# Two layers of feed-forward, mixer and memory phases with normalized residuals

A Trainium2 kernel in Tile, and a series of changes to it. Each change is traced through the code, then its result is given.

The kernel keeps the residual `x` in SBUF as four token blocks of 128 rows and runs the phases `ff1`, `mix`, `mem` and `ff2` for two layers. Each phase normalizes `x` in `pre_norm`, transposes it on TensorE into the high and low parts `hh` and `hlo`, multiplies by streamed weight blocks, and ends in `token_out`, which normalizes the result and adds it back to `x`. ScalarE sums squares through `accum_out`, VectorE does the elementwise work, and GpSimd raises the mean to the power -0.5. A modelled clock (`Clock`) runs generator tasks and so fixes the order in which instructions are issued, while `Slots` hands out shared SBUF tiles and PSUM banks. Data dependences between the issued instructions are tracked by the framework, which places the semaphores.

## The inputs

The reference program's inputs, by name, type and shape:

~~~text
x: float32 [1, 512, 1024]
mem: float32 [1, 256, 1024]
ff1_pre_g: float32 [2, 1024]
ff1_w1: float32 [2, 1024, 2816]
ff1_w3: float32 [2, 1024, 2816]
ff1_w2: float32 [2, 2816, 1024]
ff1_post_g: float32 [2, 1024]
mix_pre_g: float32 [2, 1024]
w_in: float32 [2, 1024, 5912]
b_in: float32 [2, 5912]
pool_w: float32 [2, 4, 128, 128]
pool_scale: float32 [2, 512]
cmp_pos_k: float32 [2, 32, 64]
cmp_w1_k: float32 [2, 32, 64, 256]
cmp_w2_k: float32 [2, 256, 64]
cmp_pos_v: float32 [2, 32, 64]
cmp_w1_v: float32 [2, 32, 64, 256]
cmp_w2_v: float32 [2, 256, 64]
gmlp_ln_g: float32 [2, 512]
gmlp_ln_b: float32 [2, 512]
gmlp_ws: float32 [2, 4, 128, 128]
gmlp_bs: float32 [2, 4, 128]
w_br_pool: float32 [2, 512, 1024]
w_br_nsa: float32 [2, 512, 1024]
w_br_gmlp: float32 [2, 512, 1024]
w_mix_out: float32 [2, 1024, 1024]
mix_post_g: float32 [2, 1024]
mem_pre_g: float32 [2, 1024]
mem_kv_g: float32 [2, 1024]
mem_wq: float32 [2, 1024, 1024]
mem_wk: float32 [2, 1024, 1024]
mem_wv: float32 [2, 1024, 1024]
mem_wo: float32 [2, 1024, 1024]
mem_post_g: float32 [2, 1024]
ff2_pre_g: float32 [2, 1024]
ff2_w1: float32 [2, 1024, 2816]
ff2_w3: float32 [2, 1024, 2816]
ff2_w2: float32 [2, 2816, 1024]
ff2_post_g: float32 [2, 1024]
~~~

## The kernel

This version passes the check below. Parts that the changes do not touch are left out, as marked.

~~~python
import heapq
import numpy as np
import concourse.bacc as bacc
import concourse.bass as bass
import concourse.tile as tile
from concourse import mybir
from concourse.bass_utils import run_bass_kernel_spmd
F32 = mybir.dt.float32
F32R = mybir.dt.float32r
BF = mybir.dt.bfloat16
AF = mybir.ActivationFunctionType
OP = mybir.AluOpType
AX = mybir.AxisListType
L, S, D, FF, MEM = 2, 512, 1024, 2816, 256
KD = D // 128
NT = S // 128
NF = FF // 128
EPS = 1e-6
NEG = -1e30
GC = 0.7978845608028654
GA = 0.044715
WINDOWS = (2, 4, 8, 16)
MARGIN = 3.0
GATES = 3
PHASES = ("ff1", "mix", "mem", "ff2")
DEPTH = L
FC = {"kc": 0, "vc": 1, "ks": 2, "kw": 3, "q": 4, "u": 8, "a": 12, "mg": 16}
GAIN = {"ff1_pre": 0, "ff1_post": 1, "mix_pre": 2, "mix_post": 3,
        "mem_pre": 4, "mem_post": 5, "ff2_pre": 6, "ff2_post": 7}
def feature_columns():
    cols = [np.arange(1024, 1152), np.arange(1152, 1280), np.arange(1280, 1408), np.arange(1536, 1664)]
    for c in range(4):
        cols.append(np.concatenate([512 + 64 * c + np.arange(64), 512 + 64 * (c + 4) + np.arange(64)]))
    for c in range(4):
        cols.append(1816 + 128 * c + np.arange(128))
    for c in range(4):
        cols.append(128 * c + np.arange(128))
    for c in range(24):
        cols.append(2840 + 128 * c + np.arange(128))
    return cols
def pack(inp):
# ... lines 42 to 46 left out
    def stationary(w, n):
        k = w.shape[1] // 128
        return c(w.reshape(L, k, 128, n, 128).transpose(0, 3, 2, 1, 4).reshape(L, n, 128, k * 128))
    def moving(w):
        k = w.shape[1] // 256
        return c(w.reshape(L, k, 2, 128, 2, 512).transpose(0, 4, 1, 3, 2, 5).reshape(L, 2, k, 128, 1024))
    for f in ("ff1", "ff2"):
        o[f + "_w1"] = stationary(a[f + "_w1"], NF)
        o[f + "_w3"] = stationary(a[f + "_w3"], NF)
# ... lines 56 to 58 left out
    o["wf"] = stationary(a["w_in"][:, :, allc], len(cols))
    o["bcol"] = c(a["b_in"][:, allc].reshape(L, len(cols), 128).transpose(0, 2, 1))
    t1 = np.concatenate([np.arange(1408, 1536), np.arange(1664, 1792), np.arange(1792, 1816)])
    t2 = np.arange(2328, 2840)
# ... lines 63 to 67 left out
    o["poolw"] = c(a["pool_w"].transpose(0, 2, 1, 3).reshape(L, 128, 512))
    o["pools"] = c(a["pool_scale"].reshape(L, 4, 128).transpose(0, 2, 1))
    o["cpos"] = c(np.stack([a["cmp_pos_" + s].reshape(L, 16, 128).transpose(0, 2, 1) for s in "kv"], axis=1))
    o["cw1"] = c(np.stack([a["cmp_w1_" + s].reshape(L, 4, 4, 128, 256).transpose(0, 1, 3, 2, 4)
                           .reshape(L, 4, 128, 1024) for s in "kv"], axis=1))
    o["cw2"] = c(np.stack([a["cmp_w2_" + s].reshape(L, 2, 128, 64).transpose(0, 2, 1, 3).reshape(L, 128, 128)
                           for s in "kv"], axis=1))
    o["lng"] = c(a["gmlp_ln_g"])
# ... lines 76 to 78 left out
    def branch(w):
        s = stationary(w, 8)
        return c(s.reshape(L, 4, 2, 128, 512).transpose(0, 1, 3, 2, 4).reshape(L, 4, 128, 1024))
# ... lines 82 to 91 left out
def plan(d):
    items = []
    def add(key, ap, split=True):
        items.append((key, ap, split))
    for l in range(DEPTH):
        for ph in PHASES:
            if ph in ("ff1", "ff2"):
                for i in range(NF):
                    add((l, ph, "w1", i), d[ph + "_w1"][l, i])
                    add((l, ph, "w3", i), d[ph + "_w3"][l, i])
                for h in range(2):
                    for i in range(NF // 2):
                        add((l, ph, "w2", h, i), d[ph + "_w2"][l, h, i])
            elif ph == "mix":
                for i in range(8):
                    add((l, "f", i), d["wf"][l, i])
# ... lines 108 to 116 left out
                def branch(br, name, lead=1):
                    for i in range(8 + lead):
                        if i < 8:
                            add((l, "f", 16 + 8 * br + i), d["wf"][l, 16 + 8 * br + i])
                        if i >= lead and (i - lead) % 2 == 0:
                            add((l, name, (i - lead) // 2), d[name][l, (i - lead) // 2])
                branch(2, "brg", GATES)
# ... lines 124 to 128 left out
                for h in range(2):
                    for i in range(4):
                        add((l, "wmo", h, i), d["wmo"][l, h, i])
            else:
                for i in range(5):
                    add((l, "wq", i), d["wq"][l, i])
# ... lines 135 to 146 left out
    def __init__(self, tiles):
        self.free = [(0.0, i, t) for i, t in enumerate(tiles)]
        self.n = len(self.free)
        self.gone = ()
    def pop(self):
        best = min(range(len(self.free)), key=lambda i: self.free[i][:2])
        return self.free.pop(best)
    def first(self):
        return min(x[0] for x in self.free)
    def put(self, when, *tiles):
        for t in tiles:
            if not any(t is e for e in self.gone):
                self.free.append((when, self.n, t))
                self.n += 1
    def retire(self, tiles):
        self.gone = tiles
        self.free = [x for x in self.free if not any(x[2] is e for e in tiles)]
class Task:
    __slots__ = ("gen", "done")
    def __init__(self, gen):
        self.gen, self.done = gen, False
class Clock:
    LAT = 0.15
    def __init__(self):
        self.pe = self.now = 0.0
        self.free = {"a": 0.0, "v": 0.0, "g": 0.0}
        self.heap = []
        self.seq = 0
        self.inside = False
        self.events = {}
    def op(self, eng, cost):
        t = max(self.free[eng], self.now) + cost
        self.free[eng] = t
        return t + self.LAT
    def product(self, cost):
        self.pe = self.now = max(self.pe, self.now) + cost
    def push(self, when, task):
        heapq.heappush(self.heap, (when, self.seq, task))
        self.seq += 1
    def spawn(self, gen, when=None):
        task = Task(gen)
        self.push(self.now if when is None else when, task)
        return task
    def step(self):
        when, _, task = heapq.heappop(self.heap)
        self.now = when
        self.inside = True
        try:
            w = next(task.gen)
            self.push(max(w, self.now), task)
        except StopIteration:
            task.done = True
        self.inside = False
        self.now = self.pe
    def due(self):
        if not self.inside:
            n = 0
            while self.heap and self.heap[0][0] <= self.pe:
                self.step()
                n += 1
                assert n < 100000
    def wait(self, when):
        assert not self.inside
        while self.heap and self.heap[0][0] <= when:
            self.step()
        self.pe = self.now = max(self.pe, when)
    def finish(self, task):
        assert not self.inside
        while not task.done:
            self.pe = max(self.pe, self.heap[0][0])
            self.step()
    def signal(self, key, when):
        self.events[key] = when
    def reach(self, key):
        n = 0
        while key not in self.events:
            self.step()
            n += 1
            assert n < 100000, key
        self.wait(self.events[key])
    def after(self, *keys, margin=0.0):
        for key in keys:
            while key not in self.events:
                yield self.now + 0.2
            if self.events[key] + margin > self.now:
                yield self.events[key] + margin
    def take(self, slots, keep=0):
        while len(slots.free) <= keep or slots.first() > self.now:
            yield self.now + 0.2 if len(slots.free) <= keep else slots.first()
        return slots.pop()[2]
    def get(self, slots):
        n = 0
        while not slots.free:
            self.step()
            n += 1
            assert n < 100000
        when, _, t = slots.pop()
        self.wait(when)
        return t
class Block:
    __slots__ = ("raw", "hl", "cols", "ready")
class Weights:
    def __init__(self, b, items, raws, hls):
        self.b, self.items, self.raws, self.hls = b, items, Slots(raws), Slots(hls)
        self.blocks = {}
        self.n_dma = self.n_prep = self.n_use = self.ahead = 0
        self.dma = 0.0
    def pump(self, most=3):
        b, ck = self.b, self.b.ck
        while True:
            moved = False
            if most and self.n_dma < len(self.items) and self.raws.free:
                most -= 1
                key, ap, split = self.items[self.n_dma]
# ... lines 261 to 283 left out
    def parts(self, k):
        b, n = self.b, k.cols
        raw, hi, lo = k.raw[:, :n], k.hl[:, 0, :n], k.hl[:, 1, :n]
        yield b.act(hi, raw, AF.Copy)
        r = b.tt(lo, raw, hi.bitcast(F32), OP.subtract)
        self.raws.put(r, k.raw)
        k.raw = None
        k.ready = r
        self.pump()
    def next(self, key):
        assert self.items[self.n_use][0] == key, (self.items[self.n_use][0], key)
        i = self.n_use
        self.n_use += 1
        self.pump()
        assert self.n_prep > i, key
        k = self.blocks.pop(i)
        while k.ready is None:
            self.b.ck.step()
        self.b.ck.wait(k.ready)
        return k
    def release(self, k):
        if k.hl is not None:
            self.hls.put(self.b.ck.now, k.hl)
        else:
            self.raws.put(self.b.ck.now, k.raw)
        self.pump()
def size(ap):
    n = 1
    for s in ap.shape[1:]:
        n *= s
    return n
class Builder:
    def __init__(self, tc, d, out):
        self.tc, self.nc, self.d, self.out = tc, tc.nc, d, out
        self.ck = Clock()
    def act(self, out, src, func, accum_out=None, **kw):
        self.nc.scalar.activation(out, src, func, accum_out=accum_out, **kw)
        return self.ck.op("a", 0.1 + 0.00084 * size(src) + (0.09 if accum_out is not None else 0.0))
    def tt(self, out, a, b, op):
        self.nc.vector.tensor_tensor(out, a, b, op)
        return self.ck.op("v", 0.07 + 0.00105 * size(out))
    def stt(self, out, a, s, b, op0, op1):
        self.nc.vector.scalar_tensor_tensor(out, a, s, b, op0, op1)
        return self.ck.op("v", 0.07 + 0.00105 * size(out))
    def ts(self, out, a, s0, s1=None, op0=OP.mult, op1=None):
        if op1 is None:
            self.nc.vector.tensor_scalar(out, a, s0, None, op0=op0)
        else:
            self.nc.vector.tensor_scalar(out, a, s0, s1, op0=op0, op1=op1)
        return self.ck.op("v", 0.07 + 0.0006 * size(out))
    def mm(self, out, w, x, first, last):
        ck = self.ck
        ck.due()
        self.nc.tensor.matmul(out, w, x, start=first, stop=last)
        n = size(x)
        if w.dtype == F32R:
            ck.product((n if n >= 256 else max(4 * n, 128)) / 2400)
        else:
            ck.product(4 * max(n, 64) / 2400)
    def tr(self, out, src):
        self.nc.tensor.transpose(out, src, self.ident)
        self.ck.product(0.056)
    def mm3(self, out, w, x, first, last):
        (wh, wl), (xh, xl) = w, x
        self.mm(out, wh, xh, first, False)
        self.mm(out, wh, xl, False, False)
        self.mm(out, wl, xh, False, last)
    def split(self, hi, lo, src, scale=None, bias=None):
        if scale is not None:
            yield self.act(hi, src, AF.Copy, scale=scale)
            return self.stt(lo, src, scale, hi.bitcast(F32), OP.mult, OP.subtract)
        if bias is not None:
            yield self.act(hi, src, AF.Identity, bias=bias)
            return self.stt(lo, src, bias, hi.bitcast(F32), OP.add, OP.subtract)
        yield self.act(hi, src, AF.Copy)
        return self.tt(lo, src, hi.bitcast(F32), OP.subtract)
    def row(self, dst, src_row, n, eng=None):
        (eng or self.nc.gpsimd).dma_start(dst, bass.AP(tensor=src_row.tensor, offset=src_row.offset, ap=[[0, 128], [1, n]]))
        self.ck.op("g", 1.0)
    def rstd(self, out, ss, a, b):
        n = out.shape[-1]
        v = self.small.tile([128, 4], F32, name="v", bufs=8)
        yield self.ts(v[:, :n], ss, float(a), float(b), OP.mult, OP.add)
        self.nc.gpsimd.tensor_tensor(out, v[:, :n], self.neghalf[:, :n], OP.pow)
        return self.ck.op("g", 0.46)
    def build(self):
        tc, nc, d, ck = self.tc, self.nc, self.d, self.ck
        with tc.tile_pool(name="fixed", bufs=1) as fixed, \
                tc.tile_pool(name="upper", bufs=1, side="right") as upper, \
                tc.tile_pool(name="small", bufs=4, side="right") as small, \
                tc.tile_pool(name="psum", bufs=1, space=bass.MemoryType.PSUM) as psum, \
                tc.manual_schedule():
            self.small = small
            self.x = upper.tile([128, NT, D], F32, name="x")
            self.hh = fixed.tile([128, KD, S], F32R, name="hh")
            self.hlo = fixed.tile([128, KD, S], F32R, name="hlo")
            raws = [upper.tile([128, 1024], F32, name=f"raw{i}") for i in range(3)]
            wh = [fixed.tile([128, 2, 1024], F32R, name=f"wh{i}") for i in range(4)]
            self.hl = Slots([fixed.tile([128, 2, 512], F32R, name=f"hl{i}") for i in range(12)])
            self.f = Slots([upper.tile([128, 528], F32, name=f"f{i}") for i in range(12)])
            self.ps = Slots([psum.tile([128, 512], F32, name=f"ps{i}") for i in range(8)])
            self.ident = upper.tile([128, 128], F32, name="ident")
            self.junk = upper.tile([128, 512], BF, name="junk")
            self.neghalf = upper.tile([128, 4], F32, name="neghalf")
            self.ssy = upper.tile([128, NT, 2], F32, name="ssy")
            self.ssx = upper.tile([128, NT, 2], F32, name="ssx")
            nc.vector.memset(self.neghalf, -0.5)
            nc.scalar.activation(self.junk[:, :4], self.neghalf, AF.Tanh)
            steps = [(l, ph) for l in range(DEPTH) for ph in PHASES]
            self.ws = Weights(self, plan(d), raws, wh)
            for m in range(2):
                for c in (slice(0, 512), slice(512, 1024)):
                    nc.sync.dma_start(self.x[:, m, c], d["x"][m * 128:(m + 1) * 128, c])
            rows = [ck.get(self.f) for _ in range(2)]
            for h in range(2):
                nc.scalar.dma_start(rows[h][:1, :512], d["gains"][0, GAIN["ff1_pre"], h * 512:(h + 1) * 512])
            self.ws.pump(2)
            nc.sync.dma_start(self.x[:, 2, :], d["x"][256:384])
            self.ws.pump(1)
# ... lines 403 to 407 left out
            ji = j[:, :128].bitcast(mybir.dt.int32)
            nc.gpsimd.iota(ji, pattern=[[1, 128]], base=0, channel_multiplier=-1)
            self.ts(self.ident, ji, 0.0, op0=OP.is_equal)
            self.f.put(2.0, j)
            for h in range(2):
                b = ck.get(self.ps)
                self.mm(b, ones[:1, :128], rows[h][:1, :512], True, True)
                t = self.act(ng[h][:, :512], b, AF.Copy)
                self.ps.put(t, b)
            self.f.put(t, ones, *rows)
            ck.pe = ck.now = 0.0
            ck.free["a"] = 0.0
            norm = self.pre_norms(0, ng)
            def begin(m):
                for h in range(2):
                    t = self.act(self.junk, self.x[:, m, h * 512:(h + 1) * 512], AF.Square,
                                 accum_out=self.ssx[:, m, h:h + 1])
                yield t
                yield from norm(m)
            def prefetch():
                yield 7.5
                self.ws.ahead = 2
                self.ws.pump()
            ck.spawn(prefetch())
            for m in range(NT):
                ck.spawn(begin(m), (3.3, 5.6, 9.5, 12.5)[m])
            for i, (l, ph) in enumerate(steps):
                self.at = i
                self.after = steps[i + 1] if i + 1 < len(steps) else None
                {"ff1": self.ffn, "ff2": self.ffn, "mix": self.mixer, "mem": self.memory}[ph](l, ph)
            while ck.heap:
                ck.step()
    def load_gain(self, l, ph, side, eng=None):
        g = (self.ck.get(self.f), self.ck.get(self.f))
        r = self.d["gains"][l, GAIN[f"{ph}_{side}"]]
        for h in range(2):
            self.row(g[h][:, :512], r[h * 512:(h + 1) * 512], 512, eng)
        return g
    def pre_norms(self, at, ng):
        left = [NT]
        def norm(m):
            yield from self.pre_norm(m, at, ng, left)
        return norm
    def pre_norm(self, m, at, ng, left):
        ck = self.ck
        st = self.small.tile([128, 2], F32, name="st", bufs=6)
        yield self.tt(st[:, 0:1], self.ssx[:, m, 0:1], self.ssx[:, m, 1:2], OP.add)
        yield (yield from self.rstd(st[:, 1:2], st[:, 0:1], 1.0 / D, EPS))
        xn = []
        for h in range(2):
            t = yield from ck.take(self.f)
            r = self.stt(t[:, :512], self.x[:, m, h * 512:(h + 1) * 512], st[:, 1:2], ng[h][:, :512],
                         OP.mult, OP.mult)
            xn.append((t, r))
        left[0] -= 1
        if not left[0]:
            self.f.put(r, *ng)
        last = 0.0
        for h in range(2):
            t, r = xn[h]
            yield r
            b = yield from ck.take(self.ps)
            for c in range(4):
                self.tr(b[:, c * 128:(c + 1) * 128], t[:, c * 128:(c + 1) * 128])
            self.f.put(ck.now + ck.LAT, t)
            yield ck.now + ck.LAT
            bv = b.rearrange("p (c t) -> p c t", c=4)
            s = slice(m * 128, (m + 1) * 128)
            r = yield from self.split(self.hh[:, 4 * h:4 * h + 4, s], self.hlo[:, 4 * h:4 * h + 4, s], bv)
            self.ps.put(r, b)
            last = max(last, r)
        ck.signal(("T", at, m), last)
    def proj(self, blk, bank, n0=0, n1=S):
        for k in range(KD):
            c = slice(k * 128, (k + 1) * 128)
            self.mm3(bank[:, n0:n1], (blk.hl[:, 0, c], blk.hl[:, 1, c]),
                     (self.hh[:, k, n0:n1], self.hlo[:, k, n0:n1]), k == 0, k == KD - 1)
    def project(self, key):
        blk, bank = self.ws.next(key), self.ck.get(self.ps)
        self.proj(blk, bank)
        self.ws.release(blk)
        return bank
# ... lines 490 to 504 left out
    def token_out(self, l, ph, name, lhs, ready, nk, scale, tail):
        nc, ck, ws = self.nc, self.ck, self.ws
        a, b = scale
        pg = self.load_gain(l, ph, "post")
        after = self.after
        norm = self.pre_norms(self.at + 1, self.load_gain(*after, "pre")) if after else None
        ws.ahead = 4
        nb = nk // 2
        tail = min(tail, nb)
        t0 = {}
        left = [2 * NT]
        def products(blk, i, m, bank):
            for kk in range(2):
                k = 2 * i + kk
                c = slice(kk * 512, (kk + 1) * 512)
                lh, ll = lhs(k, m)
                self.mm(bank, lh, blk.hl[:, 0, c], k == 0, False)
                self.mm(bank, lh, blk.hl[:, 1, c], False, False)
                self.mm(bank, ll, blk.hl[:, 0, c], False, k == nk - 1)
        def squares(m, h, bank):
            t = yield from ck.take(self.f)
            r = self.act(self.junk, bank, AF.Square, accum_out=self.ssy[:, m, h:h + 1])
            q = self.tt(t[:, :512], bank, pg[h][:, :512], OP.mult)
            left[0] -= 1
            if not left[0]:
                self.f.put(q, *pg)
            self.ps.put(max(r, q), bank)
            return t, r, q
        def half(m, bank):
            t, r, q = yield from squares(m, 0, bank)
            t0[m] = (t, max(r, q))
        def chain(m, bank):
            t1, r, q = yield from squares(m, 1, bank)
            yield r
            st = self.small.tile([128, 2], F32, name="sty", bufs=6)
            yield self.tt(st[:, 0:1], self.ssy[:, m, 0:1], self.ssy[:, m, 1:2], OP.add)
            yield (yield from self.rstd(st[:, 1:2], st[:, 0:1], a, b))
            xs = [self.x[:, m, h * 512:(h + 1) * 512] for h in range(2)]
            rs = []
            for h, t in enumerate((t0[m][0], t1)):
                r = self.stt(xs[h], t[:, :512], st[:, 1:2], xs[h], OP.mult, OP.add)
                self.f.put(r, t)
                rs.append(r)
            for h in range(2):
                yield rs[h]
                if after:
                    r = self.act(self.junk, xs[h], AF.Square, accum_out=self.ssx[:, m, h:h + 1])
                else:
                    nc.sync.dma_start(self.out[m * 128:(m + 1) * 128, h * 512:(h + 1) * 512], xs[h])
            if after:
                yield r
                yield from norm(m)
        banks = [ck.get(self.ps) for _ in range(NT)]
        for i in range(nb):
            for kk in range(2):
                ck.reach(ready(2 * i + kk))
            blk = ws.next((l,) + name + (0, i))
            for m in range(NT):
                products(blk, i, m, banks[m])
            ws.release(blk)
        for m in range(NT):
            ck.spawn(half(m, banks[m]), ck.now + ck.LAT)
        banks = [ck.get(self.ps) for _ in range(NT)]
        for i in range(nb - tail):
            blk = ws.next((l,) + name + (1, i))
            for m in range(NT):
                products(blk, i, m, banks[m])
            ws.release(blk)
        blks = []
        for m in range(NT):
            for i in range(tail):
                if m == 1:
                    ws.ahead = 2
                if m == 0:
                    blks.append(ws.next((l,) + name + (1, nb - tail + i)))
                blk = blks[i]
                products(blk, nb - tail + i, m, banks[m])
                if m == NT - 1:
                    ws.release(blk)
            ck.spawn(chain(m, banks[m]), ck.now + ck.LAT + (2.0 if m == 2 and after else 0.0))
    def ffn(self, l, ph):
        tc, nc, ck = self.tc, self.nc, self.ck
        with tc.tile_pool(name=f"{ph}{l}", bufs=1) as pool:
            g = [ck.get(self.hl) for _ in range(12)]
            g += [pool.tile([128, 2, 512], F32R, name=f"g{i}") for i in range(NF - 12)]
            def gate(i, a, b):
                t = yield from ck.take(self.f)
                tv = t[:, :512]
                yield self.act(tv, a, AF.Tanh, scale=0.5)
                self.stt(tv, tv, 1.0, a, OP.add, OP.mult)
                r = self.tt(tv, b, tv, OP.mult)
                self.ps.put(r, a, b)
                yield r
                r = yield from self.split(g[i][:, 0, :], g[i][:, 1, :], tv)
                self.f.put(r, t)
                ck.signal(("g", self.at, i), r)
            keys = [(l, ph, w, i) for i in range(2) for w in ("w1", "w3")]
            banks = []
            for bank in self.first_blocks(keys):
                banks.append(bank)
                if len(banks) % 2 == 0:
                    ck.spawn(gate(len(banks) // 2 - 1, *banks[-2:]), ck.now + ck.LAT)
            for i in range(2, NF):
                a = self.project((l, ph, "w1", i))
                b = self.project((l, ph, "w3", i))
                ck.spawn(gate(i, a, b), ck.now + ck.LAT)
            def lhs(k, m):
                t = slice(m * 128, (m + 1) * 128)
                return g[k][:, 0, t], g[k][:, 1, t]
            at = self.at
            self.token_out(l, ph, (ph, "w2"), lhs, lambda k: ("g", at, k), NF, (4.0 / D, 16.0 * EPS), 4)
            self.hl.put(ck.now, *g[:12])
    def gelu(self, out, z2, zh, t, scale):
        yield self.stt(t, z2, 1.0 / GA, zh, OP.add, OP.mult)
        yield self.act(t, t, AF.Tanh, scale=scale * GC * GA)
        return self.stt(out, t, 1.0, zh, OP.add, OP.mult)
    def mixer(self, l, ph):
        tc, nc, d, ck = self.tc, self.nc, self.d, self.ck
        F, H, PS, ws, at = self.f, self.hl, self.ps, self.ws, self.at
        with tc.tile_pool(name=f"mix{l}", bufs=1) as pool, \
                tc.tile_pool(name=f"mixu{l}", bufs=1, side="right") as high, \
                tc.tile_pool(name=f"mixs{l}", bufs=1, side="right") as few:
            extra = [high.tile([128, 528], F32, name=f"mf{i}") for i in range(8)]
            F.put(ck.now, *extra)
            KW = pool.tile([128, 2, 2, 576], F32R, name="KW")
            V = [pool.tile([128, 2, 2, 2, 64], F32R, name=f"V{j}") for j in range(NT)]
            VC = pool.tile([32, 2, 2, 64], F32R, name="VC")
            msel = high.tile([128, 512], BF, name="msel")
            mwin = high.tile([128, 384], BF, name="mwin")
            mcmp = high.tile([128, NT, 32], BF, name="mcmp")
            wmask = high.tile([128, 128], BF, name="wmask")
            rv = high.tile([128, 1], F32, name="rv")
            zero = pool.tile([128, 128], F32, name="zero")
            bcol = high.tile([128, 40], F32, name="bcol")
            bhalf = high.tile([128, 40], F32, name="bhalf")
            gates = high.tile([128, NT, 24], F32, name="gates")
            psc = high.tile([128, 4], F32, name="psc")
            icnt = high.tile([128, 4, 16], F32, name="icnt")
            cpos = pool.tile([128, 2, 16], F32, name="cpos")
            cw2 = pool.tile([128, 2, 128], F32, name="cw2")
            kcf = pool.tile([128, 2, 32], F32, name="kcf")
            nc.scalar.dma_start(bcol, d["bcol"][l])
            nc.scalar.dma_start(cpos, d["cpos"][l].rearrange("s p c -> p s c"))
            nc.scalar.dma_start(cw2, d["cw2"][l].rearrange("s p c -> p s c"))
            nc.scalar.dma_start(psc, d["pools"][l])
            rows = {}
            def load_rows():
                yield from ck.after(("T", at, NT - 1))
                for name, src, n in (("gm", d["brow"][l, 280:792], 512), ("nsa", d["brow"][l, 0:280], 280),
                                     ("lng", d["lng"][l], 512), ("lnb", d["lnb"][l], 512), ("bs", d["bs"][l], 512)):
                    t = yield from ck.take(F)
                    self.row(t[:, :n], src, n)
                    rows[name] = t
                    ck.signal(("row", at, name), ck.now + 4.0)
                    yield ck.now + 1.5
            def consts():
                yield from ck.after(("T", at, NT - 1))
                dve = nc.vector
                ji = yield from ck.take(F)
                jv = ji[:, :128].bitcast(mybir.dt.int32)
                nc.gpsimd.iota(jv, pattern=[[1, 128]], base=0, channel_multiplier=-1)
                jc = ji[:, 128:256].bitcast(mybir.dt.int32)
                nc.gpsimd.iota(jc.rearrange("p (m n) -> p m n", m=NT), pattern=[[-128, NT], [16, 32]], base=31,
                               channel_multiplier=-1)
                jw = ji[:, 256:272].bitcast(mybir.dt.int32)
                nc.gpsimd.iota(jw, pattern=[[1, 16]], base=1, channel_multiplier=0)
                ck.op("g", 1.5)
                yield self.ts(bhalf, bcol, 0.5)
                ck.signal(("bias", at), ck.now)
                yield ck.now + 2.0
                dve.memset(zero, 0.0)
                dve.tensor_copy(msel[:, :384], zero[:, 0:1].to_broadcast([128, 384]))
                yield ck.op("v", 0.5)
                self.ts(msel[:, 384:], jv, 0.0, NEG, OP.is_gt, OP.mult)
                self.ts(mwin[:, :128], jv, 0.0, NEG, OP.is_le, OP.mult)
                dve.tensor_copy(mwin[:, 128:256], zero)
                yield ck.op("v", 0.1)
                dve.tensor_copy(mwin[:, 256:], msel[:, 384:])
                self.ts(mcmp.rearrange("p m n -> p (m n)"), jc, 0.0, NEG, OP.is_gt, OP.mult)
                yield self.ts(rv, jc[:, 0:1], 0.0, op0=OP.is_le)
                self.ts(wmask, jv, 0.0, op0=OP.is_ge)
                for i, w in enumerate(WINDOWS):
                    self.ts(icnt[:, i, :], jw, float(w), op0=OP.min)
                dve.reciprocal(icnt, icnt)
                r = ck.op("v", 0.1)
                F.put(r, ji)
                ck.signal(("consts", at), r)
            ck.spawn(load_rows())
            ck.spawn(consts())
            KS = [ck.get(H), ck.get(H)]
            T = {}
            Q = [None] * 4
            def tokens(i, bank):
                for g in range(2):
                    r = slice(g * 64, (g + 1) * 64)
                    t = yield from ck.take(F)
                    T[i, g] = t
                    nc.vector.memset(t[:, 508:528], 0.0)
                    yield ck.op("v", 0.06)
                    p = self.act(t[0:64, 0:512], bank[r, :], AF.Identity, bias=bcol[r, i:i + 1])
                    q = self.ts(t[64:128, 0:511], bank[r, 1:512], bcol[r, i:i + 1], op0=OP.add)
                    yield max(p, q)
                PS.put(ck.now, bank)
                yield from blocks_of(i)
            B = {}
            def blocks_of(s):
                out = []
                for half in range(2):
                    b = yield from ck.take(F)
                    bv = b[:, :512].rearrange("p (a g n) -> p a g n", a=8, g=2)
                    for g in range(2):
                        src = T[s, g][:, 16 * half:16 * half + 512]
                        src = src.rearrange("p (n r) -> p r n", r=16)[:, 0:16:2, :]
                        r = self.tt(bv[:, :, g, :], src,
                                    cpos[:, s, 8 * half:8 * half + 8, None].to_broadcast([128, 8, 32]), OP.add)
                    out.append(b)
                F.put(r, T[s, 0], T[s, 1])
                B[s] = out
                ck.signal(("B", at, s), r)
            def keys_evac(bank, i, dst, key):
                r = 0.0
                for g in range(2):
                    own, other = slice(g * 64, (g + 1) * 64), slice((1 - g) * 64, (2 - g) * 64)
                    bias = bcol[own, i:i + 1]
                    yield self.act(dst(g, own, 0), bank[own, :], AF.Identity, bias=bias)
                    for p in (own, other):
                        r = self.stt(dst(g, p, 1), bank[own, :], bias, dst(g, own, 0).bitcast(F32),
                                     OP.add, OP.subtract)
                    r = max(r, self.act(dst(g, other, 0), bank[own, :], AF.Identity, bias=bias))
                    yield r
                PS.put(ck.now, bank)
                ck.signal((key, at), ck.now)
            def queries(c, bank):
                q = yield from ck.take(H)
                for g in range(2):
                    own, other = slice(g * 64, (g + 1) * 64), slice((1 - g) * 64, (2 - g) * 64)
                    bias = bcol[own, 4 + c:5 + c]
                    yield self.act(q[own, g, :], bank[own, :], AF.Identity, bias=bias)
                    r = self.stt(q[other, g, :], bank[own, :], bias, q[own, g, :].bitcast(F32), OP.add, OP.subtract)
                PS.put(r, bank)
                Q[c] = q
                ck.signal(("q", at, c), r)
            for i, bank in enumerate(self.first_blocks([(l, "f", i) for i in range(4)])):
                if i < 2:
                    task = tokens(i, bank)
                elif i == 2:
                    task = keys_evac(bank, 2, lambda g, p, a: KS[g][p, a, :], "ks")
                else:
                    task = keys_evac(bank, 3, lambda g, p, a: KW[p, g, a, 32:544], "kw")
                ck.spawn(task, ck.now + ck.LAT)
# ... lines 755 to 770 left out
            def hidden(s):
# ... lines 772 to 774 left out
                for hh in range(2):
                    self.act(z[:, 128 + hh * 64:192 + hh * 64], hid[s][hh][:, :64], AF.Square)
                    r = self.act(z[:, hh * 64:hh * 64 + 64], hid[s][hh][:, :64], AF.Copy, scale=0.5)
                PS.put(r, *hid[s])
                yield r
# ... lines 780 to 782 left out
                if s == 0:
                    for hh in range(2):
                        self.mm(b[:64, :64], cw2[:, 0, hh * 64:hh * 64 + 64], z[:, hh * 64:hh * 64 + 64],
                                hh == 0, hh == 1)
                    yield ck.now + ck.LAT
                    for p in (slice(0, 64), slice(64, 128)):
                        r = self.act(kcf[p, :, :].rearrange("p g n -> p (g n)"), b[:64, :64], AF.Copy)
                    PS.put(r, b)
                    F.put(ck.now, z)
                    yield r
                    for o in (0, 544):
                        yield self.act(KW[:, :, 0, o:o + 32], kcf, AF.Copy)
                        r = self.tt(KW[:, :, 1, o:o + 32], kcf, KW[:, :, 0, o:o + 32].bitcast(F32), OP.subtract)
                    ck.signal(("kc", at), r)
# ... lines 797 to 819 left out
            VG = [None] * NT
            def gated_values(m, bank):
# ... lines 822 to 831 left out
                st = few.tile([128, 6], F32, name="bst", bufs=4)
                mv = few.tile([128, 2], F32, name="bmv", bufs=4)
                rs = few.tile([128, 1], F32, name="brs", bufs=4)
# ... lines 835 to 848 left out
            ck.spawn(hidden(0), ck.now + ck.LAT)
            def by_token(blk, k0, k1, n, banks):
                for k in range(k0, k1):
                    c = slice((k - k0) * n, (k - k0 + 1) * n)
                    for m in range(NT):
                        t = slice(m * 128, (m + 1) * 128)
                        o = banks[m][:, :n]
                        self.mm(o, self.hh[:, k, t], blk.hl[:, 0, c], k == 0, False)
                        self.mm(o, self.hh[:, k, t], blk.hl[:, 1, c], False, False)
                        self.mm(o, self.hlo[:, k, t], blk.hl[:, 0, c], False, k == KD - 1)
                ws.release(blk)
# ... lines 860 to 870 left out
            def mask_ws(blk):
                yield from ck.after(("consts", at))
                r = self.tt(wst[:, :512].rearrange("p (g t) -> p g t", g=4),
                            blk.raw[:, :512].rearrange("p (g t) -> p g t", g=4),
                            wmask[:, None, :].to_broadcast([128, 4, 128]), OP.mult)
                yield r
                ws.release(blk)
                ck.signal(("wst", at), ck.now)
# ... lines 879 to 900 left out
            GM = [None] * 4
# ... lines 902 to 919 left out
            MH = [None] * KD
            def gate_evac(br, dc, bank):
                t = yield from ck.take(F)
                i = 16 + 8 * br + dc
                r = self.act(t[:, :512], bank, AF.Tanh, scale=0.5, bias=bhalf[:, i:i + 1])
                PS.put(r, bank)
                sig[br, dc] = t
                ck.signal(("sig", at, br, dc), r)
# ... lines 928 to 984 left out
            PL = [None] * 4
            pw = ws.next((l, "poolw"))
            def windows(g, bank):
# ... lines 988 to 1006 left out
                e = few.tile([128, 16], F32, name="pe", bufs=4)
# ... lines 1008 to 1036 left out
            def lhs(k, m):
                t = slice(m * 128, (m + 1) * 128)
                return MH[k][:, 0, t], MH[k][:, 1, t]
            self.token_out(l, "mix", ("wmo",), lhs, lambda k: ("mh", at, k), KD, (1.0 / D, 4.0 * EPS), 4)
            H.put(ck.now, *MH)
    def attention(self, few, o):
# ... lines 1043 to 1046 left out
        P = {}
        order = [("s", 3), ("s", 2), ("s", 1), ("w", 0), ("w", 1), ("w", 2), ("w", 3)]
        spreads = [(1, 0), (1, 1), (1, 2), (1, 3), (0, 0), (2, 0), (2, 1), (2, 2), (2, 3)]
        def softmax(n, kind, m, bank, p, parts):
            c, g = divmod(n, 2)
            h = c + 4 * g
            st = few.tile([128, 3, 4], F32, name="ast", bufs=10)
# ... lines 1054 to 1082 left out
                    def qk(o, k, s, w):
                        for a in range(2):
                            self.mm(bank[:, o:o + w], Q[c][:, g, t], k(a)[:, s:s + w], a == 0, a == 1)
# ... lines 1086 to 1133 left out
        PT = {}
        def parts(n, br, j, bank, pt, c, rows):
            if j == 3:
                nc.gpsimd.tensor_copy(pt[:, :, 256:384], zero[:, None, :].to_broadcast([128, 2, 128]))
                ck.op("g", 1.0)
            r = yield from self.split(pt[:rows, 0, c], pt[:rows, 1, c], bank[:rows, c])
            PS.put(r, bank)
            PT[n, br, j] = (pt, slice(256, 512) if j == 3 else c, rows)
            ck.signal(("pt", at, n, br, j), r)
# ... lines 1143 to 1173 left out
    def memory(self, l, ph):
        tc, nc, d, ck = self.tc, self.nc, self.d, self.ck
        F, H, PS, ws, at = self.f, self.hl, self.ps, self.ws, self.at
        with tc.tile_pool(name=f"mem{l}", bufs=1) as pool, tc.tile_pool(name=f"mems{l}", bufs=1, side="right") as few:
            extra = [pool.tile([128, 2, 512], F32R, name=f"mh{i}") for i in range(8)]
            H.put(ck.now, *extra)
            kvg = pool.tile([128, 8], F32, name="kvg")
            mss = pool.tile([128, 4], F32, name="mss")
            mrs = pool.tile([128, 2], F32, name="mrs")
            nc.scalar.dma_start(kvg, d["kvg"][l])
            MT = []
# ... lines 1185 to 1222 left out
            Q = [None] * 8
            def queries(i, bank):
                q = yield from ck.take(H)
                r = yield from self.split(q[:, 0, :], q[:, 1, :], bank)
                PS.put(r, bank)
                Q[i] = q
                ck.signal(("mq", at, i), r)
# ... lines 1230 to 1233 left out
            K = [None] * 4
            def keys(i, bank):
                k = yield from ck.take(H)
                r = yield from self.split(k[:, 0, :], k[:, 1, :], bank)
                PS.put(r, bank)
                K[i] = k
                ck.signal(("mk", at, i), r)
# ... lines 1241 to 1252 left out
            P, PT = {}, {}
            VM = {}
            def softmax(h, mp, b, p):
                st = few.tile([128, 4, 2], F32, name="mst", bufs=8)
# ... lines 1257 to 1288 left out
            def parts(h, j, b, pt):
                r = yield from self.split(pt[:, 0, :], pt[:, 1, :], b)
                PS.put(r, b)
                PT[h, j] = pt
                ck.signal(("mpt", at, h, j), r)
# ... lines 1294 to 1306 left out
            def outputs(h, cc, b):
                q = Q[2 * h + cc]
                r = yield from self.split(q[:, 0, :], q[:, 1, :], b)
                PS.put(r, b)
                ck.signal(("mo", at, 2 * h + cc), r)
            def valuer():
                for h in range(4):
# ... lines 1314 to 1323 left out
                    H.put(ck.now, PT.pop((h, 0)), PT.pop((h, 1)))
            def values_evac(half, banks):
                for j in range(2):
                    v = yield from ck.take(H)
                    r = yield from self.split(v[:, 0, :], v[:, 1, :], banks[j])
                    PS.put(r, banks[j])
                    VM[j, half] = v
                ck.signal(("vm", at, half), r)
# ... lines 1332 to 1352 left out
            def lhs(k, m):
                t = slice(m * 128, (m + 1) * 128)
                return Q[k][:, 0, t], Q[k][:, 1, t]
# ... lines 1356 to 1358 left out
def kernel(**inputs):
# ... lines 1360 to 1363 left out
    for name, arr in arrays.items():
        full = f"in_{name}_dram"
        d[name] = nc.dram_tensor(full, list(arr.shape), mybir.dt.from_np(arr.dtype), kind="ExternalInput").ap()
        maps[full] = arr
    out = nc.dram_tensor("out_0_dram", [1, S, D], F32, kind="ExternalOutput").ap()
# ... lines 1369 to 1373 left out
~~~

## The check

Each version is built for the chip and then run in the instruction-level simulator with its race detector on. The run must end, and the outputs must be finite and agree with the reference within bounds. A version can fail by a data race (a PSUM bank conflict among them), a semaphore race, a deadlock, NaN or inf, wrong values, a read of memory that it has not written, or a refusal by the build. The simulator fills memory that was never written with NaN and refuses most reads of bytes that still belong to an earlier tile. Tile gives a tile its slot at its first write; tiles of one tag take their slots in the order in which the code first writes them, while other ready work may be reordered; a deadlock over slots is found when the kernel is built.

## Change 1, to the kernel above

~~~diff
--- before.py
+++ after.py
@@ -21,6 +21,7 @@
 GA = 0.044715
 WINDOWS = (2, 4, 8, 16)
 MARGIN = 3.0
+SLACK = 2.0
 GATES = 3
 PHASES = ("ff1", "mix", "mem", "ff2")
 DEPTH = L
@@ -366,6 +367,11 @@
         yield self.ts(v[:, :n], ss, float(a), float(b), OP.mult, OP.add)
         self.nc.gpsimd.tensor_tensor(out, v[:, :n], self.neghalf[:, :n], OP.pow)
         return self.ck.op("g", 0.46)
+    def rstd_of(self, out, s0, s1, b):
+        v = self.small.tile([128, 4], F32, name="v", bufs=8)
+        yield self.ts(v[:, :1], s0, s1, float(b), OP.add, OP.add)
+        self.nc.gpsimd.tensor_tensor(out, v[:, :1], self.neghalf[:, :1], OP.pow)
+        return self.ck.op("g", 0.56)
     def build(self):
         tc, nc, d, ck = self.tc, self.nc, self.d, self.ck
         with tc.tile_pool(name="fixed", bufs=1) as fixed, \
@@ -387,6 +393,8 @@
             self.neghalf = upper.tile([128, 4], F32, name="neghalf")
             self.ssy = upper.tile([128, NT, 2], F32, name="ssy")
             self.ssx = upper.tile([128, NT, 2], F32, name="ssx")
+            self.consts = (upper.tile([128, 40], F32, name="bcol"), upper.tile([128, 2, 16], F32, name="cpos"),
+                           upper.tile([128, 4], F32, name="psc"))
             nc.vector.memset(self.neghalf, -0.5)
             nc.scalar.activation(self.junk[:, :4], self.neghalf, AF.Tanh)
             steps = [(l, ph) for l in range(DEPTH) for ph in PHASES]
@@ -420,7 +428,7 @@
             norm = self.pre_norms(0, ng)
             def begin(m):
                 for h in range(2):
-                    t = self.act(self.junk, self.x[:, m, h * 512:(h + 1) * 512], AF.Square,
+                    t = self.act(self.junk, self.x[:, m, h * 512:(h + 1) * 512], AF.Square, scale=D ** -0.5,
                                  accum_out=self.ssx[:, m, h:h + 1])
                 yield t
                 yield from norm(m)
@@ -451,8 +459,7 @@
     def pre_norm(self, m, at, ng, left):
         ck = self.ck
         st = self.small.tile([128, 2], F32, name="st", bufs=6)
-        yield self.tt(st[:, 0:1], self.ssx[:, m, 0:1], self.ssx[:, m, 1:2], OP.add)
-        yield (yield from self.rstd(st[:, 1:2], st[:, 0:1], 1.0 / D, EPS))
+        yield (yield from self.rstd_of(st[:, 1:2], self.ssx[:, m, 0:1], self.ssx[:, m, 1:2], EPS))
         xn = []
         for h in range(2):
             t = yield from ck.take(self.f)
@@ -465,7 +472,7 @@
         last = 0.0
         for h in range(2):
             t, r = xn[h]
-            yield r
+            yield r + (SLACK if at and m > 1 else 0.0)
             b = yield from ck.take(self.ps)
             for c in range(4):
                 self.tr(b[:, c * 128:(c + 1) * 128], t[:, c * 128:(c + 1) * 128])
@@ -548,7 +555,7 @@
             for h in range(2):
                 yield rs[h]
                 if after:
-                    r = self.act(self.junk, xs[h], AF.Square, accum_out=self.ssx[:, m, h:h + 1])
+                    r = self.act(self.junk, xs[h], AF.Square, scale=D ** -0.5, accum_out=self.ssx[:, m, h:h + 1])
                 else:
                     nc.sync.dma_start(self.out[m * 128:(m + 1) * 128, h * 512:(h + 1) * 512], xs[h])
             if after:
@@ -563,7 +570,7 @@
                 products(blk, i, m, banks[m])
             ws.release(blk)
         for m in range(NT):
-            ck.spawn(half(m, banks[m]), ck.now + ck.LAT)
+            ck.spawn(half(m, banks[m]), ck.now + ck.LAT + 2.8 + 1.4 * m)
         banks = [ck.get(self.ps) for _ in range(NT)]
         for i in range(nb - tail):
             blk = ws.next((l,) + name + (1, i))
@@ -604,6 +611,11 @@
                 banks.append(bank)
                 if len(banks) % 2 == 0:
                     ck.spawn(gate(len(banks) // 2 - 1, *banks[-2:]), ck.now + ck.LAT)
+            if ph == "ff1":
+                bcol, cpos, psc = self.consts
+                nc.scalar.dma_start(bcol, self.d["bcol"][l])
+                nc.scalar.dma_start(cpos, self.d["cpos"][l].rearrange("s p c -> p s c"))
+                nc.scalar.dma_start(psc, self.d["pools"][l])
             for i in range(2, NF):
                 a = self.project((l, ph, "w1", i))
                 b = self.project((l, ph, "w3", i))
@@ -635,21 +647,17 @@
             wmask = high.tile([128, 128], BF, name="wmask")
             rv = high.tile([128, 1], F32, name="rv")
             zero = pool.tile([128, 128], F32, name="zero")
-            bcol = high.tile([128, 40], F32, name="bcol")
             bhalf = high.tile([128, 40], F32, name="bhalf")
             gates = high.tile([128, NT, 24], F32, name="gates")
-            psc = high.tile([128, 4], F32, name="psc")
             icnt = high.tile([128, 4, 16], F32, name="icnt")
-            cpos = pool.tile([128, 2, 16], F32, name="cpos")
             cw2 = pool.tile([128, 2, 128], F32, name="cw2")
             kcf = pool.tile([128, 2, 32], F32, name="kcf")
-            nc.scalar.dma_start(bcol, d["bcol"][l])
-            nc.scalar.dma_start(cpos, d["cpos"][l].rearrange("s p c -> p s c"))
-            nc.scalar.dma_start(cw2, d["cw2"][l].rearrange("s p c -> p s c"))
-            nc.scalar.dma_start(psc, d["pools"][l])
+            bcol, cpos, psc = self.consts
             rows = {}
             def load_rows():
                 yield from ck.after(("T", at, NT - 1))
+                nc.gpsimd.dma_start(cw2, d["cw2"][l].rearrange("s p c -> p s c"))
+                ck.op("g", 0.6)
                 for name, src, n in (("gm", d["brow"][l, 280:792], 512), ("nsa", d["brow"][l, 0:280], 280),
                                      ("lng", d["lng"][l], 512), ("lnb", d["lnb"][l], 512), ("bs", d["bs"][l], 512)):
                     t = yield from ck.take(F)
~~~

It moves the norm's 1/D into the `Square` passes, adds `rstd_of` for `pre_norm`, keeps `bcol`, `cpos` and `psc` in persistent tiles loaded during `ff1`, moves the `cw2` load into `load_rows`, and shifts some task start times. Two things are to be checked: whether every writer of `ssx` applies the scale `rstd_of` relies on, and whether the `cw2` load is issued before `hidden` reads `cw2`.

`begin(m)` fills the two `ssx` columns of a token block for the first phase, and `chain` refills them for each later one. Both now pass `scale=D ** -0.5` to `AF.Square`. The Trainium skill's page "ScalarE: Activation LUTs" gives func(scale * in + bias), so each column sums x²/1024 over 512 features. `rstd_of` forms `s0` + `s1` + `EPS` and raises it to -0.5, so 1/D enters once.

`load_rows` issues the `cw2` DMA straight after `ck.after(("T", at, NT - 1))`, ahead of any `ck.take(F)`. `pre_norm` signals that event as it issues the last split of block 3. The loop over `first_blocks` yields four banks whose 512 columns are all read, so 4 × 24 products over block 3 follow that split. At 0.107 µs or more each they span over 10 µs, and every `mm` calls `ck.due()`, which lets the polling `load_rows` proceed. `hidden(0)` is spawned after that loop, so its `cw2` read follows the DMA in issue order, and the tracked dependence makes it wait for the data. The loads of `bcol`, `cpos` and `psc` are issued in `ffn` for `ff1`, before the same layer's `mixer` runs. In the second layer they come after the first layer's `token_out`, which needed what the readers of these tiles produce, so the tracked dependences hold the new loads behind those reads.

Verdict: it passes the check.

Result: the version passed the check.

## Change 2, on top of change 1

~~~diff
--- before.py
+++ after.py
@@ -530,7 +530,7 @@
                 self.mm(bank, ll, blk.hl[:, 0, c], False, k == nk - 1)
         def squares(m, h, bank):
             t = yield from ck.take(self.f)
-            r = self.act(self.junk, bank, AF.Square, accum_out=self.ssy[:, m, h:h + 1])
+            r = self.act(self.junk, bank, AF.Square, scale=a ** 0.5, accum_out=self.ssy[:, m, h:h + 1])
             q = self.tt(t[:, :512], bank, pg[h][:, :512], OP.mult)
             left[0] -= 1
             if not left[0]:
~~~

It passes `scale=a ** 0.5` to the `Square` activation in `squares`, so that the sums accumulated into `ssy` carry the factor `a`. Two things are to be checked: whether the factor `a` is applied exactly once between `squares` and the `rstd` call in `chain`, and whether `q`, the product of `bank` and `pg[h]`, stays independent of that scale.

`half` calls `squares` with h = 0 and `chain` calls it with h = 1, so both `ssy` columns come from the edited line. By the Trainium skill's page "ScalarE: Activation LUTs", ACTIVATE applies the scale before the function, so each element contributes a·x². `chain` adds the columns into `st[:, 0:1]`, which now holds a·ss. It then calls `self.rstd(st[:, 1:2], st[:, 0:1], a, b)`, whose `tensor_scalar` multiplies by `float(a)` again before adding `b`. The factor is applied twice, and the root is taken of a²·ss + b.

`q` is `bank` times `pg[h][:, :512]`, read from PSUM without a scale. The numerator is therefore unchanged, and nothing cancels the extra factor. In `ffn`, `a` is 4/1024, so with `b` at 16·1e-6 the reciprocal root is up to 16 times too large, the full factor being reached where a²·ss is far above `b`. In `mixer`, `a` is 1/1024 and it is up to 32 times too large. The `stt` into `xs[h]` adds these oversized branches to the residual, which the last phase stores as the output.

Verdict: it gives wrong values.

Result: the version gave wrong values.

~~~text
output 0 (1, 512, 1024): relative error 2.228e+01 (under 2e-2 is asked for); farthest at (0, 480, 699): 374.0526428222656 for 5.324558734893799
~~~

## Change 3, to the kernel above

~~~diff
--- before.py
+++ after.py
@@ -548,7 +548,7 @@
             for h in range(2):
                 yield rs[h]
                 if after:
-                    r = self.act(self.junk, xs[h], AF.Square, accum_out=self.ssx[:, m, h:h + 1])
+                    r = self.act(self.junk, xs[h], AF.Square, scale=D ** -0.5, accum_out=self.ssx[:, m, h:h + 1])
                 else:
                     nc.sync.dma_start(self.out[m * 128:(m + 1) * 128, h * 512:(h + 1) * 512], xs[h])
             if after:
@@ -563,7 +563,7 @@
                 products(blk, i, m, banks[m])
             ws.release(blk)
         for m in range(NT):
-            ck.spawn(half(m, banks[m]), ck.now + ck.LAT)
+            ck.spawn(half(m, banks[m]), ck.now + ck.LAT + 2.8 + 1.4 * m)
         banks = [ck.get(self.ps) for _ in range(NT)]
         for i in range(nb - tail):
             blk = ws.next((l,) + name + (1, i))
~~~

It adds `scale=D ** -0.5` to the `Square` activation in `chain` that fills `ssx`, and starts each `half` task later by an amount that grows with `m`. Two things are to be checked: whether each `half(m)` has set `t0[m]` before `chain(m)` reads it, and whether `ssx` reaches the `rstd` call in `pre_norm` with 1/D applied exactly once.

`half(m)` starts 0.15 + 2.8 + 1.4·m after the first half's products, that is between 2.95 and 7.15 µs. In `mixer`, `nk` = 8 gives `nb` = 4 and `tail` = 4, so each token block costs 4 × 6 products of 512/2400, or 5.1 µs, before `chain(m, banks[m])` is spawned. `chain` therefore starts from 5.27 µs for m = 0 and 20.6 µs for m = 3, and reads `t0[m][0]` only after its own `squares` and `rstd`. `t0[m]` is set in time.

`pre_norm` adds the two `ssx` columns and calls `self.rstd(st[:, 1:2], st[:, 0:1], 1.0 / D, EPS)`, which multiplies by 1/1024. `begin` fills `ssx` with plain squares, so the first phase gets 1/D once. `chain` fills it for every later phase with x²/1024, and `rstd` divides by 1024 again. The root is taken of ss/D² + `EPS`, so the normalized rows are up to 32 times too large, the full factor being reached where ss/D² is far above `EPS`. The tanh in the `ff2` gate is not linear in its input, so the post norm cannot undo the factor, and the output is wrong.

Verdict: it gives wrong values.

Result: the version gave wrong values.

~~~text
output 0 (1, 512, 1024): relative error 1.009e+00 (under 2e-2 is asked for); farthest at (0, 276, 458): -7.573773384094238 for 8.74963665008545
~~~

## Change 4, on top of change 1

~~~diff
--- before.py
+++ after.py
@@ -530,7 +530,7 @@
                 self.mm(bank, ll, blk.hl[:, 0, c], False, k == nk - 1)
         def squares(m, h, bank):
             t = yield from ck.take(self.f)
-            r = self.act(self.junk, bank, AF.Square, accum_out=self.ssy[:, m, h:h + 1])
+            r = self.act(self.junk, bank, AF.Square, scale=a ** 0.5, accum_out=self.ssy[:, m, h:h + 1])
             q = self.tt(t[:, :512], bank, pg[h][:, :512], OP.mult)
             left[0] -= 1
             if not left[0]:
@@ -544,8 +544,7 @@
             t1, r, q = yield from squares(m, 1, bank)
             yield r
             st = self.small.tile([128, 2], F32, name="sty", bufs=6)
-            yield self.tt(st[:, 0:1], self.ssy[:, m, 0:1], self.ssy[:, m, 1:2], OP.add)
-            yield (yield from self.rstd(st[:, 1:2], st[:, 0:1], a, b))
+            yield (yield from self.rstd_of(st[:, 1:2], self.ssy[:, m, 0:1], self.ssy[:, m, 1:2], b))
             xs = [self.x[:, m, h * 512:(h + 1) * 512] for h in range(2)]
             rs = []
             for h, t in enumerate((t0[m][0], t1)):
~~~

It scales the `Square` activation in `squares` by `a ** 0.5` and replaces the add and `rstd` call in `chain` with one `rstd_of` call on the two `ssy` columns. Two things are to be checked: whether the value raised to the power equals `a` times the sum of squares plus `b`, and whether every column of `st` that is later read has been written.

`squares` is called by `half` for column 0 and by `chain` for column 1 of `ssy`, and both calls take the edited `Square`. A scale of √a inside the square makes each column a times the sum over its 512 features; √a is 1/16 in `ffn` and 1/32 in `mixer`. In `rstd_of`, `self.ts(v[:, :1], s0, s1, float(b), OP.add, OP.add)` adds the second column as a per-partition scalar and then adds `b`. The value raised to -0.5 is a·ss + b, with `a` applied once, because the `rstd` call that multiplied by `a` is gone.

`st` is a [128, 2] tile. `rstd_of` writes `st[:, 1:2]` through the `OP.pow` instruction, and the only later reads are the two `stt` calls with `st[:, 1:2]`. `st[:, 0:1]` is no longer written, and the add that wrote it and the `rstd` that read it are both removed. Besides `out` and the two `ssy` columns, `rstd_of` touches only `v[:, :1]`, which it writes before it reads, and `self.neghalf[:, :1]`, which it reads; `neghalf` was filled by a memset in `build`. Every column read has been written.

Verdict: it passes the check.

Result: the version passed the check.

## Change 5, on top of change 4

~~~diff
--- before.py
+++ after.py
@@ -472,7 +472,7 @@
         last = 0.0
         for h in range(2):
             t, r = xn[h]
-            yield r + (SLACK if at and m > 1 else 0.0)
+            yield r
             b = yield from ck.take(self.ps)
             for c in range(4):
                 self.tr(b[:, c * 128:(c + 1) * 128], t[:, c * 128:(c + 1) * 128])
@@ -530,7 +530,7 @@
                 self.mm(bank, ll, blk.hl[:, 0, c], False, k == nk - 1)
         def squares(m, h, bank):
             t = yield from ck.take(self.f)
-            r = self.act(self.junk, bank, AF.Square, scale=a ** 0.5, accum_out=self.ssy[:, m, h:h + 1])
+            r = self.act(self.junk, bank, AF.Square, accum_out=self.ssy[:, m, h:h + 1])
             q = self.tt(t[:, :512], bank, pg[h][:, :512], OP.mult)
             left[0] -= 1
             if not left[0]:
~~~

It removes the `SLACK` delay before the transposes in `pre_norm` and drops `scale=a ** 0.5` from the `Square` activation in `squares`. Two things are to be checked: whether the transposes into `b` remain ordered after the writes of `t` without the delay, and whether the `ssy` columns given to `rstd_of` in `chain` carry the factor `a`.

`pre_norm` issues both `stt` writes of the `t` tiles in its first loop, and only the second loop issues `self.tr`. The remaining `yield r` waits for the modelled end of that `stt`, and in the built program the transpose is held by the tracked dependence on the write of `t`. `SLACK` only held the task until 2.0 after `r` on the modelled clock, for blocks 2 and 3 of every phase but the first. The transposes stay ordered after the writes.

In the version it starts from, `chain` calls `self.rstd_of(st[:, 1:2], self.ssy[:, m, 0:1], self.ssy[:, m, 1:2], b)`, which forms `s0` + `s1` + `b` and has no argument for `a`. The edited `squares` now accumulates plain x², so the columns carry no factor. The root is taken of ss + b where a·ss + b is needed. With `a` = 4/1024 in `ffn` the result is about 1/16 of the right one, and with 1/1024 in `mixer` about 1/32. The `stt` into `xs[h]` then adds branches that are that much too small to the residual, so the stored output is wrong.

Verdict: it gives wrong values.

Result: the version gave wrong values.

~~~text
output 0 (1, 512, 1024): relative error 9.357e-01 (under 2e-2 is asked for); farthest at (0, 264, 431): 0.9081088304519653 for 14.90555191040039
~~~

## Change 6, on top of change 4

~~~diff
--- before.py
+++ after.py
@@ -554,7 +554,7 @@
             for h in range(2):
                 yield rs[h]
                 if after:
-                    r = self.act(self.junk, xs[h], AF.Square, scale=D ** -0.5, accum_out=self.ssx[:, m, h:h + 1])
+                    r = self.act(self.junk, xs[h], AF.Square, accum_out=self.ssx[:, m, h:h + 1])
                 else:
                     nc.sync.dma_start(self.out[m * 128:(m + 1) * 128, h * 512:(h + 1) * 512], xs[h])
             if after:
@@ -569,7 +569,7 @@
                 products(blk, i, m, banks[m])
             ws.release(blk)
         for m in range(NT):
-            ck.spawn(half(m, banks[m]), ck.now + ck.LAT + 2.8 + 1.4 * m)
+            ck.spawn(half(m, banks[m]), ck.now + ck.LAT)
         banks = [ck.get(self.ps) for _ in range(NT)]
         for i in range(nb - tail):
             blk = ws.next((l,) + name + (1, i))
~~~

It drops `scale=D ** -0.5` from the `Square` activation in `chain` that fills `ssx`, and removes the added delay before each `half` task. Two things are to be checked: whether the `ssx` columns that `rstd_of` reads in `pre_norm` carry 1/D in every phase, and whether each first-half bank is returned to `self.ps` only after both reads in `squares`.

`begin` still passes `scale=D ** -0.5`, so the `ssx` columns carry 1/D for the first of the 2 × 4 steps. `chain` refills the same columns for the seven later steps, now with plain squares over 512 features each. In the version it starts from, `pre_norm` hands both columns to `rstd_of`, which forms `s0` + `s1` + `EPS` and divides by nothing. From the second step on, the root is taken of ss + `EPS` in place of ss/1024 + `EPS`, and the normalized rows come out about 32 times too small. In the `ff2` gate, tanh(0.5·a) + 1 then moves towards 1, so the gating is weakened and the post norm's rescaling cannot restore it.

`squares` issues the `Square` read and the `OP.mult` read of `bank` before `self.ps.put(max(r, q), bank)`. A later taker waits for that time on the modelled clock, and its matmul follows both reads in issue order. Starting `half` earlier moves the reads and the `put` together, so the banks are safe. The unscaled `ssx` alone makes the output wrong.

Verdict: it gives wrong values.

Result: the version gave wrong values.

~~~text
output 0 (1, 512, 1024): relative error 9.577e-01 (under 2e-2 is asked for); farthest at (0, 417, 830): 4.211370468139648 for -13.68124771118164
~~~
